# Two-layer trunk of mLSTM, band and memory attention with channel mixers

A Trainium2 kernel in Tile, and a series of changes to it. Each change is traced through the code, then its result is given.

The kernel holds 512 tokens of width 1024 transposed in eight `xT` tiles, keeps a DRAM copy in `xspill`, and runs two mixing layers with a channel mixer after each. Most fp32 operands are split into a high and a low F32R part, and `mm3` multiplies them by three matmuls that accumulate in PSUM. The opening projects the memory into keys and values for both layers and spills them to `spill`, from which `load_memory_kv` later reads them; inside `tc.manual_schedule` the TensorE, ScalarE and VectorE instructions keep the order of the code. SBUF tiles share slots by tag, for example 50 for `u`, and the eight PSUM banks are divided into three `mm`, three `sc` and two `tr`. The framework records every access to an SBUF, PSUM or DRAM tile and generates the waits from these records, while `pin` also fixes the issue order of chosen instructions.

## The inputs

The reference program's inputs, by name, type and shape:

~~~text
x: float32 [1, 512, 1024]
mem: float32 [1, 256, 1024]
norm_mix_g: float32 [2, 1024]
norm_ffn_g: float32 [2, 1024]
a_w_in: float32 [1, 1024, 3336]
a_gate_b: float32 [1, 8]
a_conv_w: float32 [1, 4, 1536]
a_conv_b: float32 [1, 1536]
a_head_g: float32 [1, 768]
a_w_out: float32 [1, 1024, 1024]
kv_norm_g: float32 [1024]
w_kv: float32 [1024, 1536]
b_w_in: float32 [1, 1024, 1024]
b_rel_bias: float32 [1, 12, 192]
b_w_out: float32 [1, 1024, 1024]
mem_w_kv: float32 [2, 1024, 512]
ffn_w_up: float32 [2, 1024, 5632]
ffn_conv_w: float32 [2, 3, 2816]
ffn_conv_b: float32 [2, 2816]
ffn_w_down: float32 [2, 2816, 1024]
final_g: float32 [1024]
~~~

## The kernel

This version passes the check below. Parts that the changes do not touch are left out, as marked.

~~~python
from contextlib import ExitStack
from itertools import islice
import concourse.bass as bass
import concourse.tile as tile
from concourse import mybir
from concourse._compat import with_exitstack
from concourse.masks import make_identity
F32 = mybir.dt.float32
F32R = mybir.dt.float32r
I32 = mybir.dt.int32
AF = mybir.ActivationFunctionType
ALU = mybir.AluOpType
AX = mybir.AxisListType
P = 128
D = 1024
S = 512
KT = D // P
TT = S // P
MEM = 256
AW = 768
AH = 4
DH = AW // AH
BH = 12
HD = 64
DFF = 2816
RW = 640
FT = DFF // P
EPS = 1e-6
NEG = -1e30
BIG = 3e38
VECS = (
# ... lines 32 to 35 left out
PLAIN, UNSCALED, GROUP, LAST = 5, 3, 4, 6
UNITS = {PLAIN - 1: (0, 1, 2, 3), 5: (None, 4), 6: (None, 5), 7: (None, 6), 8: (None, 7)}
UNITS.update((j, (2 * j - 10, 2 * j - 9)) for j in range(9, 21))
H = S // 2
def f(ap):
    return ap.bitcast(F32)
@with_exitstack
def trunk(
    ctx: ExitStack,
    tc: tile.TileContext,
    x,
    mem,
    vecs,
    a_w_in,
# ... lines 50 to 54 left out
    b_w_out,
    mem_w_kv,
    ffn_w_up,
    ffn_w_down,
    final_g,
    out,
):
    nc = tc.nc
    V, A, G = nc.vector, nc.scalar, nc.gpsimd
    cpool = ctx.enter_context(tc.tile_pool(name="cpool", bufs=1))
    pool = ctx.enter_context(tc.tile_pool(name="pool", bufs=1))
    psum = ctx.enter_context(tc.tile_pool(name="psum", bufs=1, space=bass.MemoryType.PSUM))
    HALF = 16
    sizes = {"u": (50, S), "pt": (2, 5 * S), "wr": (3, D), "t": (8, S), "wh2": (1, D), "wl2": (1, D), "rb": (3, S)}
    sizes.update({"bias": (4, S), "wl0": (1, D + HALF), "fl": (4, S), "s0": (6, 16), "wh0": (1, D + HALF)})
    sizes.update({"wl1": (1, D + HALF), "s1": (6, 16), "fh": (4, S), "wh1": (1, D + HALF), "s2": (14, 16)})
    bufs = {tag: n for tag, (n, _) in sizes.items()}
    pbufs = {"mm": 3, "sc": 3, "tr": 2}
    count = [0]
    dram = ctx.enter_context(tc.tile_pool(name="dram", bufs=1, space=bass.MemoryType.DRAM))
    def sb(tag, shape, dtype=F32):
        count[0] += 1
        return pool.tile(shape, dtype, tag=tag, name=f"{tag}{count[0]}", bufs=bufs[tag])
    def ps(tag):
        count[0] += 1
        return psum.tile([P, S], F32, tag=tag, name=f"p{tag}{count[0]}", bufs=pbufs[tag])
    for tag, (n, size) in sizes.items():
        pool.tile([P, size], F32, tag=tag, name=f"first_{tag}", bufs=n)
    smalls = [0]
    def small(n=4, dtype=F32):
        smalls[0] += 1
        i = smalls[0] % 26
        return sb("s0" if i < 6 else "s1" if i < 12 else "s2", [P, 16], dtype)[:, :n]
    ident = cpool.tile([P, P], F32, name="ident")
    make_identity(nc, ident)
    ones = cpool.tile([P, P], F32, name="ones")
    V.memset(ones, 1.0)
    onesr = cpool.tile([P, P], F32R, name="onesr")
    V.tensor_copy(onesr, ones)
    maskf = cpool.tile([P, P], F32, name="maskf")
# ... lines 95 to 99 left out
    eps = cpool.tile([P, 1], F32, name="eps")
    V.memset(eps, EPS)
    mcf = cpool.tile([P, 3, 2], F32, name="mcf")
    V.memset(mcf, 0.0)
# ... lines 104 to 108 left out
    HEADS = (slice(0, HD), slice(HD, P))
    pin = tc.keep_in_program_order
    def split(hi, lo, src, on_act=True, pinned=False):
        high = A.copy(hi, src) if on_act else V.tensor_copy(hi, src)
        low = V.tensor_tensor(out=lo, in0=src, in1=f(hi), op=ALU.subtract)
        if pinned:
            pin(high)
            pin(low)
    def load(src, a, b, extra=None):
        n = b + (extra.shape[-1] if extra is not None else 0)
        raw = sb("wr", [P, D])[:, : a * n].rearrange("p (a b) -> p a b", a=a)
        if isinstance(src, list):
            for i, one in enumerate(src):
                nc.sync.dma_start(raw[:, i, :], one)
        else:
            nc.sync.dma_start(raw[:, :, :b], src)
        if extra is not None:
            nc.sync.dma_start(raw[:, :, b:], extra)
        return raw
    turn = [0]
    def weight_tiles(a, b, block=None):
        i = turn[0] % 3 if block is None else block
        turn[0] = i + 1
        tiles = []
        for tag in ("wh", "wl"):
            t = sb(f"{tag}{i}", [P, D + HALF * (i < 2)], F32R)
            at = HALF if i < 2 and (block is None) == (tag == "wh") else 0
            tiles.append(t[:, at : at + a * b].rearrange("p (a b) -> p a b", a=a))
        return tiles
    def parts(raw, pinned=False, block=None):
        _, a, b = raw.shape
        hi, lo = weight_tiles(a, b, block)
        split(hi, lo, raw, pinned=pinned)
        return hi, lo
    def halves(raw):
        _, a, b = raw.shape
        return weight_tiles(a, b)
    def weights(*args):
        return parts(load(*args))
    def rows(w, c0, n, k0=0, k1=None):
        k1 = k1 if k1 is not None else w.shape[0] // P
        return w[k0 * P : k1 * P, c0 : c0 + n].rearrange("(k p) c -> p k c", p=P)
    def mm3(o, lh, ll, rh, rl, first, last, more=False):
        nc.tensor.matmul(o, lh, rh, start=first, stop=False, skip_group_check=more)
        nc.tensor.matmul(o, lh, rl, start=False, stop=False, skip_group_check=more)
        nc.tensor.matmul(o, ll, rh, start=False, stop=last, skip_group_check=more)
    def project(w, c0, act, tag="mm"):
        n = len(act)
        wh, wl = weights(rows(w, c0, P), n, P)
        o = ps(tag)
        for k in range(n):
            mm3(o, wh[:, k, :], wl[:, k, :], act[k][0], act[k][1], k == 0, k == n - 1)
            yield
        return o
    def run(gen):
        while True:
            try:
                next(gen)
            except StopIteration as end:
                return end.value
    def chain(*gens):
        for g in gens:
            yield from g
    def pair_of(a, b):
        first = yield from a
        second = yield from b
        return first, second
    def weave(job, filler, each, lead=0):
        due = lead
        for n in chain([0], job):
            due += each if n is None else each * n
            while due >= 1:
                due -= 1
                next(filler, None)
    def until(there, filler):
        while not there():
            next(filler)
    def rsqrt(y, v):
        n = v.shape[-1]
        yi = y.bitcast(I32)
        V.tensor_scalar(yi, v.bitcast(I32), 1, None, op0=ALU.logical_shift_right)
        V.tensor_scalar(yi, yi, -1, 0x5F3759DF, op0=ALU.mult, op1=ALU.add)
        t = small(n)
        for _ in range(3):
            V.tensor_mul(t, y, y)
            V.scalar_tensor_tensor(t, t, -0.5, v, op0=ALU.mult, op1=ALU.mult)
            V.scalar_tensor_tensor(y, t, 1.5, y, op0=ALU.add, op1=ALU.mult)
    def diagonal(c):
        cs = [small(TT, F32R) for _ in range(2)]
        split(*cs, c, on_act=False)
        dgs = []
        for c in cs:
            dg = sb("t", [P, S], F32R)
            V.tensor_tensor(
                out=dg.rearrange("p (a b) -> p a b", a=TT),
                in0=ident.unsqueeze(1).to_broadcast([P, TT, P]),
                in1=f(c).unsqueeze(2).to_broadcast([P, TT, P]),
                op=ALU.mult,
            )
            dgs.append(dg)
        return dgs
    def spread(dgs, tag):
        o = ps(tag)
        for i, dg in enumerate(dgs):
            nc.tensor.matmul(o, onesr, dg, start=i == 0, stop=i == 1)
        return o
    def logarithms():
        pin(A.preload_act_table_set("natural_log_exp_and_others"))
    class Norm:
        def __init__(self):
            self.acc = self.row = None
        def add(self, t):
            if self.acc is None:
                self.acc = sb("rb", [P, S])
                A.activation(self.acc, t, AF.Square)
            else:
                sq = sb("t", [P, S])
                A.activation(sq, t, AF.Square)
                V.tensor_add(self.acc, self.acc, sq)
        def finish(self):
            parts = [sb("t", [P, S], F32R) for _ in range(2)]
            split(*parts, self.acc)
            yield 7.4
            o = ps("sc")
            for i, part in enumerate(parts):
                nc.tensor.matmul(o, onesr, part, start=i == 0, stop=i == 1)
            v, r, t = sb("rb", [P, S]), sb("t", [P, S]), sb("t", [P, S])
            A.activation(t, o, AF.Ln, scale=1.0 / D, bias=eps)
            V.tensor_scalar(v, o, 1.0 / D, EPS, op0=ALU.mult, op1=ALU.add)
            A.activation(r, t, AF.Exp, scale=-0.5)
            A.activation(t, r, AF.Square)
            yield 4
            V.scalar_tensor_tensor(t, t, -0.5, v, op0=ALU.mult, op1=ALU.mult)
            self.row = sb("rb", [P, S])
            V.scalar_tensor_tensor(self.row, t, 1.5, r, op0=ALU.add, op1=ALU.mult)
        def scale(self, o):
            v, r, t, self.col = small(), small(), small(), small()
            V.tensor_scalar(v, o, 1.0 / D, EPS, op0=ALU.mult, op1=ALU.add)
            A.activation(t, o, AF.Ln, scale=1.0 / D, bias=eps)
            A.activation(r, t, AF.Exp, scale=-0.5)
            V.tensor_mul(t, r, r)
            V.scalar_tensor_tensor(t, t, -0.5, v, op0=ALU.mult, op1=ALU.mult)
            V.scalar_tensor_tensor(self.col, t, 1.5, r, op0=ALU.add, op1=ALU.mult)
        def diagonals(self):
            self.dg = diagonal(self.col)
        def spread(self):
            b = spread(self.dg, "sc")
            self.row = sb("rb", [P, S])
            V.tensor_copy(self.row, b)
    def scaled(t, g):
        hi, lo = sb("u", [P, S], F32R), sb("u", [P, S], F32R)
        A.activation(hi, t, AF.Copy, scale=g)
        V.scalar_tensor_tensor(lo, t, g, f(hi), op0=ALU.mult, op1=ALU.subtract)
        return hi, lo
    col = {}
    raw_vectors = {}
    def load_vectors(i, stage=None, copy=V.tensor_copy):
        n = sum(k for _, k in VECS[i])
        at = sum(k for group in VECS[:i] for _, k in group)
        if stage != 1:
            raw_vectors[i] = sb("t", [P, P])
            nc.sync.dma_start(raw_vectors[i][:n, :], vecs[at : at + n, :])
        if stage != 0:
            tp = ps("tr")
            nc.tensor.transpose(tp[:, :n], raw_vectors[i][:n, :], ident[:n, :n])
            cols = cpool.tile([P, n], F32, name=f"cols{i}")
            copy(cols, tp[:, :n])
            c = 0
            for name, k in VECS[i]:
                col[name] = cols[:, c : c + k]
                c += k
    gateb = cpool.tile([P, 2 * AH], F32, name="gateb")
    spill = [dram.tile([P, D], F32, name=f"memkv{l}") for l in range(2)]
    def two_rows():
        return sb("u", [P, S]).rearrange("p (a b) -> p a b", a=2)
    memr, kraw, vraw = ([two_rows() for _ in range(KT // 2)] for _ in range(3))
    for q in range(KT // 2 + 1):
        if q < KT // 2:
            nc.sync.dma_start(memr[q], mem[:, q * MEM : (q + 1) * MEM].rearrange("(m p) c -> p m c", p=P))
        if q:
            nc.sync.dma_start(vraw[q - 1], rows(mem_w_kv[0], MEM, MEM, 2 * q - 2, 2 * q))
        if q < KT // 2:
            nc.sync.dma_start(kraw[q], rows(mem_w_kv[0], 0, MEM, 2 * q, 2 * q + 2))
    xw = [sb("pt", [P, 5 * S]) for _ in range(2)]
    xr = [xw[T // 2][:, (T % 2) * D : (T % 2 + 1) * D] for T in range(TT)]
    kraw1 = [load(rows(mem_w_kv[1], 0, MEM, 4 * u, 4 * u + 4), 4, MEM) for u in range(2)]
    load_vectors(0, 0)
    for T in range(TT):
        nc.sync.dma_start(xr[T], x[T * P : (T + 1) * P, :])
    nc.sync.dma_start(gateb, bass.AP(tensor=a_gate_b.tensor, offset=a_gate_b.offset, ap=[[0, P], [1, 2 * AH]]))
    vraw1 = [load(rows(mem_w_kv[1], MEM, MEM, 4 * u, 4 * u + 4), 4, MEM) for u in range(2)]
    def key_products(os_, wh, wl, k0):
        for k in range(wh.shape[1]):
            for i, o in enumerate(os_):
                c = slice(i * P, (i + 1) * P)
                mm3(o, wh[:, k, c], wl[:, k, c], *memT[k0 + k], k0 + k == 0, k0 + k == KT - 1)
    def value_products(os_, wh, wl, k0):
        for k in range(wh.shape[1]):
            for m, o in enumerate(os_):
                lh, ll = (t[:, m * P : (m + 1) * P] for t in memT[k0 + k])
                mm3(o, lh, ll, wh[:, k, :], wl[:, k, :], k0 + k == 0, k0 + k == KT - 1)
    def value_products_by_parts(os_, wh, wl, k0):
        n = wh.shape[1]
        for part, w in ((0, wh), (1, wh), (0, wl)):
            for k in range(n):
                for m, o in enumerate(os_):
                    a = memT[k0 + k][part][:, m * P : (m + 1) * P]
                    first = k0 + k == 0 and part == 0 and w is wh
                    nc.tensor.matmul(o, a, w[:, k, :], start=first, stop=w is wl and k0 + k == KT - 1)
    kept = []
    def store():
        for o, t in kept:
            pin(G.dma_start(o, t))
        kept.clear()
    def keep(l, i, os_, copy=V.tensor_copy):
        t = sb("u", [P, S])
        for c, o in enumerate(os_):
            copy(t[:, c * MEM : (c + 1) * MEM], o)
        kept.append((spill[l][:, i * S : (i + 1) * S], t))
    def two_banks(*tags):
        return [ps(tag)[:, :MEM] for tag in tags]
    memT, xT = [], []
    norm = Norm()
    ss = small(2 * TT).rearrange("p (c t) -> p c t", c=2)
    def square(T, c, on_act):
        sq, xc, sm = sb("t", [P, S]), xr[T][:, c * S : (c + 1) * S], ss[:, c, T : T + 1]
        if on_act:
            A.activation(sq, xc, AF.Square, accum_out=sm)
        else:
            V.tensor_tensor_reduce(
                out=sq, in0=xc, in1=xc, scale=1.0, scalar=0.0, op0=ALU.mult, op1=ALU.add, accum_out=sm
            )
    def x_tile(j):
        tp = ps(("sc", "tr")[j % 2])
        for T in range(TT):
            nc.tensor.transpose(tp[:, T * P : (T + 1) * P], xr[T][:, j * P : (j + 1) * P], ident)
        xT.append(sb("fh" if j < KT // 2 else "fl", [P, S]))
        A.copy(xT[j], tp)
    acts, scaled_x = [], []
    xspill = dram.tile([KT, P, S], F32, name="xspill")
    def x_scaled(j):
        scaled_x.append(sb("t", [P, S]))
        pin(
            V.scalar_tensor_tensor(
                scaled_x[j], xT[j], col["gmix"][:, j : j + 1], norm.row, op0=ALU.mult, op1=ALU.mult
            )
        )
        acts.append((sb("u", [P, S], F32R), sb("u", [P, S], F32R)))
        A.copy(acts[j][0], scaled_x[j])
    def x_low(j):
        V.tensor_tensor(out=acts[j][1], in0=scaled_x[j], in1=f(acts[j][0]), op=ALU.subtract)
    def reload_x():
        for j in range(KT):
            xT[j] = sb("fh" if j < KT // 2 else "fl", [P, S])
            tc.keep_in_program_order(nc.sync.dma_start(xT[j], xspill[j]))
    def value_weights(hf, u):
        n = AW // 2
        ex = rows(a_w_in, 4 * AW, 2 * AH, 2 * u, 2 * u + 2) if hf else None
        return load(rows(a_w_in, 2 * AW + hf * n, n, 2 * u, 2 * u + 2), 2, n, ex)
    with tc.manual_schedule(engines={mybir.EngineType.PE, mybir.EngineType.Activation, mybir.EngineType.DVE}):
        logarithms()
        w = ps("mm")
        def warm(n):
            for _ in range(n):
                nc.tensor.matmul(w[:, :P], ones, ones, start=True, stop=True)
        def memory_rows(q, tag, ks):
            tp = ps(tag)
            for i in ks:
                for m in range(2):
                    nc.tensor.transpose(
                        tp[:, (2 * i + m) * P : (2 * i + m + 1) * P], memr[q][:, m, i * P : (i + 1) * P], ident
                    )
            return tp
        def high_low():
            return [sb("u", [P, S], F32R) for _ in range(2)]
        def halved(pair):
            return [t.rearrange("p (a b) -> p a b", a=2) for t in pair]
        warm(6)
        ko = two_banks("mm", "mm")
        kws = [halved(high_low()) for _ in range(KT // 2)]
        vws = [halved(high_low()) for _ in range(KT // 2)]
        parts_of = [high_low() for _ in range(KT // 2)]
        for hi, lo in parts_of:
            for i in range(2):
                memT.append((hi[:, i * MEM : (i + 1) * MEM], lo[:, i * MEM : (i + 1) * MEM]))
        (kh, kl), (hi, lo) = kws[0], parts_of[0]
        for i, tag in enumerate(("tr", "sc")):
            c = slice(i * MEM, (i + 1) * MEM)
            tp = memory_rows(0, tag, (i,))
            A.copy(hi[:, c], tp[:, c])
            if i:
                A.copy(kh[:, i, :], kraw[0][:, i, :])
                V.tensor_tensor(out=lo[:, c], in0=tp[:, c], in1=f(hi)[:, c], op=ALU.subtract)
            else:
                V.tensor_copy(kh[:, i, :], kraw[0][:, i, :])
            V.tensor_tensor(out=kl[:, i, :], in0=kraw[0][:, i, :], in1=f(kh)[:, i, :], op=ALU.subtract)
            if not i:
                V.tensor_tensor(out=lo[:, c], in0=tp[:, c], in1=f(hi)[:, c], op=ALU.subtract)
        split(*vws[0], vraw[0])
        warm(2)
        vo = two_banks("mm", "sc")
        for a, b in ((kh, memT[0][0]), (kl, memT[0][0]), (kh, memT[0][1])):
            for i, o in enumerate(ko):
                nc.tensor.matmul(o, a[:, 0, i * P : (i + 1) * P], b, start=a is kh and b is memT[0][0], stop=False)
        for q in range(KT // 2):
            if q:
                key_products(ko, *(t[:, :1, :] for t in kws[q]), 2 * q)
            if q < KT // 2 - 1:
                tp = memory_rows(q + 1, ("tr", "sc")[q % 2], range(2))
            key_products(ko, *(t[:, 1:, :] for t in kws[q]), 2 * q + 1)
            if q < KT // 2 - 1:
                split(*parts_of[q + 1], tp)
                split(*kws[q + 1], kraw[q + 1])
                split(*vws[q + 1], vraw[q + 1])
            else:
                kws1 = [parts(kraw1[0], block=0)]
                keep(0, 0, ko)
                kws1.append(parts(kraw1[1], block=1))
            value_products(vo, *vws[q], 2 * q)
        keep(0, 1, vo)
        ko = two_banks("mm", "mm")
        for u in range(2):
            key_products(ko, *kws1[u], 4 * u)
        for T in range(TT):
            square(T, 0, True)
            square(T, 1, T == 0)
        V.tensor_add(ss[:, 0, :], ss[:, 0, :], ss[:, 1, :])
        norm.scale(ss[:, 0, :])
        norm.diagonals()
        vws1 = [parts(vraw1[0])]
        x_tile(0)
        load_vectors(0, 1, A.copy)
        for j in range(1, KT):
            x_tile(j)
        for j in range(KT):
            pin(G.dma_start(xspill[j], xT[j]))
        store()
        norm.spread()
        vws1.append(halves(vraw1[1]))
        A.copy(vws1[1][0], vraw1[1])
        vo = two_banks("mm", "sc")
        value_products_by_parts(vo, *vws1[0], 0)
        keep(1, 0, ko, A.copy)
        raw = value_weights(1, 0)
        vw = [halves(raw)]
        A.copy(vw[0][0], raw)
        x_scaled(0)
        V.tensor_tensor(out=vws1[1][1], in0=vraw1[1], in1=f(vws1[1][0]), op=ALU.subtract)
        x_scaled(1)
        V.tensor_tensor(out=vw[0][1], in0=raw, in1=f(vw[0][0]), op=ALU.subtract)
        x_low(0)
        x_scaled(2)
        x_low(1)
        value_products_by_parts(vo, *vws1[1], 4)
        keep(1, 1, vo, A.copy)
        store()
    def head_queries(t, scale=1.0):
        qs, ls = ([sb("u", [P, S], F32R) for _ in range(2)] for _ in range(2))
        for h, r in enumerate(HEADS):
            G.memset(f(ls[h])[HEADS[1 - h], :], 0.0)
            A.activation(qs[h][r, :], t[r, :], AF.Copy, scale=scale)
            V.scalar_tensor_tensor(ls[h][r, :], t[r, :], scale, f(qs[h])[r, :], op0=ALU.mult, op1=ALU.subtract)
        for h, r in enumerate(HEADS):
            A.copy(qs[h][HEADS[1 - h], :], f(qs[h])[r, :])
        return qs, ls
    def head_keys(t):
        ks = [sb("u", [P, S], F32R) for _ in range(2)]
        for h, r in enumerate(HEADS):
            A.copy(ks[h][r, :], t[r, :])
            V.tensor_tensor(out=ks[h][HEADS[1 - h], :], in0=t[r, :], in1=f(ks[h])[r, :], op=ALU.subtract)
        return ks
    def head_scores(o, h, q, tsl, k, c, first, keys_first=False):
        for i, part in enumerate(q):
            a, b = part[h][:, tsl], k[h][:, c]
            if keys_first:
                a, b = b, a
            nc.tensor.matmul(o, a, b, start=first and i == 0, stop=i == 1)
    def load_memory_kv(l):
        raw = sb("wr", [P, D])
        nc.sync.dma_start(raw, spill[l])
        k = head_keys(raw[:, :S])
        vs = []
        for m in range(2):
            v = sb("u", [P, S], F32R).rearrange("p (h c) -> p h c", h=4)
            src = raw[:, S + m * MEM : S + (m + 1) * MEM].rearrange("p (h c) -> p h c", h=4)
            split(v[:, :, :HD], v[:, :, HD:], src)
            vs.append(v)
        return k, vs
    def values(outs):
        s, t = sb("t", [P, S]), sb("t", [P, S])
        for o, r in zip(outs, HEADS):
            A.copy(t[r, :], o[HD:, :])
            V.tensor_tensor(out=s[r, :], in0=o[:HD, :], in1=t[r, :], op=ALU.add)
        hi, lo = sb("u", [P, S], F32R), sb("u", [P, S], F32R)
        split(hi, lo, s)
        return hi, lo
    def queries(o, row):
        if row is None:
            return head_queries(o, HD**-0.5)
        q = sb("t", [P, S])
        V.scalar_tensor_tensor(q, o, HD**-0.5, row, op0=ALU.mult, op1=ALU.mult)
        return head_queries(q)
    def scores(outs, q, tsl, k, c):
        for h in range(2):
            head_scores(outs[h], h, q, tsl, k, c, True)
    def memory_attention(q, kv, hp, mixes):
# ... lines 515 to 519 left out
        def softmax(T2):
            ss = [ps("sc").rearrange("p (t m) -> p t m", t=2) for _ in range(2)]
            for i in range(2):
                T = 2 * T2 + i
                scores([s[:, i, :] for s in ss], q, slice(T * P, (T + 1) * P), k, slice(hp * MEM, (hp + 1) * MEM))
                yield
            for h in range(2):
                mx, sm = small(2), small(2)
                V.tensor_reduce(mx, ss[h], axis=AX.X, op=ALU.max, negate=True)
                e = sb("t", [P, S]).rearrange("p (t m) -> p t m", t=2)
                for i in range(2):
                    A.activation(e[:, i, :], ss[h][:, i, :], AF.Exp, bias=mx[:, i : i + 1], accum_out=sm[:, i : i + 1])
                V.reciprocal(sm, sm)
                for i in range(2):
# ... lines 534 to 536 left out
        def transposed(T2):
            for h in range(2):
                tp = ps("tr").rearrange("p (a t c) -> p a t c", a=2, t=2)
                for i in range(2):
                    for a in range(2):
                        nc.tensor.transpose(tp[:, a, i, :], es[T2, h][:, i, a * P : (a + 1) * P], ident)
                tsl = slice(2 * T2 * P, 2 * (T2 + 1) * P)
                split(pth[h][:, :, tsl], ptl[h][:, :, tsl], tp.rearrange("p a t c -> p a (t c)"))
                yield
        yield from softmax(0)
# ... lines 547 to 550 left out
        for h in range(2):
            o2 = ps("tr")
            outs.append(o2)
            for i, (a, p) in enumerate(((0, pth), (0, ptl), (1, pth), (1, ptl))):
                nc.tensor.matmul(o2, vs[a][:, 2 * hp + h, :], p[h][:, a, :], start=i == 0, stop=i == 3)
            yield
        mixes[6 + hp] = values(outs)
        yield
    class OutProjection:
        def __init__(self, w, mixes, *groups):
            self.w, self.mixes, self.o = w, mixes, {}
            self.groups, self.n = groups, [0] * len(groups)
        def part(self, g, *ks):
            j0, j1, tag = self.groups[g]
            if j0 not in self.o:
                self.o.update((j, ps(tag)) for j in range(j0, j1))
            cols = slice(j0 * P, j1 * P)
            wh, wl = weights([self.w[k * P : (k + 1) * P, cols] for k in ks], len(ks), (j1 - j0) * P)
            for i, k in enumerate(ks):
                self.n[g] += 1
                for j in range(j0, j1):
                    c = slice((j - j0) * P, (j - j0 + 1) * P)
                    mm3(self.o[j], wh[:, i, c], wl[:, i, c], *self.mixes[k], self.n[g] == 1, self.n[g] == KT)
                    yield
        def finish(self, gnames):
            logarithms()
            norm = Norm()
            acts = [[] for _ in gnames]
            for j in range(KT):
                o = self.o[j] if j in self.o else run(project(self.w, j * P, self.mixes))
                V.tensor_add(xT[j], xT[j], o)
                pin(G.dma_start(xspill[j], xT[j]))
                norm.add(xT[j])
                for a, g in zip(acts, gnames):
                    a.append(scaled(xT[j], g[:, j : j + 1]))
            return norm, acts
    class ChannelMixer:
        def __init__(self, l, act, norm, gain, beside):
            self.l, self.act, self.norm, self.gain, self.beside = l, act, norm, gain, beside
            self.w, self.fw, self.fb = ffn_w_up[l], col[f"fw{l}"], col[f"fb{l}"]
            self.hid, self.ready, self.down = [], [], {}
        def taps(self, j, acc, src):
            for c in (1, 0):
                n = 2 - c
                V.scalar_tensor_tensor(
                    acc[:, n:], src[:, : S - n], self.fw[:, c * FT + j : c * FT + j + 1], acc[:, n:],
                    op0=ALU.mult, op1=ALU.add,
                )
                yield
        def last_tap(self, j, acc, src):
            A.activation(
                acc, src, AF.Identity, scale=self.fw[:, 2 * FT + j : 2 * FT + j + 1], bias=self.fb[:, j : j + 1]
            )
        def keep(self, t):
            hi, lo = sb("u", [P, S], F32R), sb("u", [P, S], F32R)
            split(hi, lo, t)
            self.hid.append((hi, lo))
        def plain(self, j):
            scale = self.norm.row if j < UNSCALED else None
            act = self.act if j < UNSCALED else self.ready
            gate = project(self.w, DFF + j * P, act)
            up = project(self.w, j * P, act, "sc")
            if self.norm.row is None:
                both = pair_of(gate, up)
                weave(self.norm.finish(), both, 1)
                og, ou = yield from both
                scale = self.norm.row
            else:
                og = yield from gate
                ou = None
            acc = sb("t", [P, S])
            src = og
            if scale is not None:
                src = sb("t", [P, S])
                V.tensor_tensor(out=src, in0=og, in1=scale, op=ALU.mult)
            self.last_tap(j, acc, src)
            for _ in self.taps(j, acc, src):
                pass
            A.activation(acc, acc, AF.Silu)
            if scale is not None:
                V.tensor_mul(acc, acc, scale)
            if ou is None:
                ou = yield from up
            V.tensor_tensor(out=acc, in0=ou, in1=acc, op=ALU.mult)
            self.keep(acc)
        def forms(self):
            for j in range(KT):
                V.scalar_tensor_tensor(
                    xT[j], xT[j], self.gain[:, j : j + 1], self.norm.row, op0=ALU.mult, op1=ALU.mult
                )
                hi, lo = sb("u", [P, S], F32R), sb("u", [P, S], F32R)
                split(hi, lo, xT[j])
                self.ready.append((hi, lo))
                yield
            self.sums = []
            for k in range(KT // 2):
                b1, b2 = xT[k], xT[k + KT // 2]
                forms = []
                ta, tb = sb("t", [P, S]), sb("t", [P, S])
# ... lines 650 to 654 left out
                ):
                    V.tensor_tensor(out=o, in0=x, in1=y, op=ALU.subtract)
                for t in (ta, tb):
                    for h in (t[:, :H], t[:, H:]):
                        both = sb("u", [P, S], F32R)
                        split(both[:, :H], both[:, H:], h)
                        forms.append(both)
                self.sums.append(forms)
                yield
        def load_down(self, q):
            g, jj = divmod(q, KT // 2)
            return load(rows(ffn_w_down[self.l], 2 * jj * P, 2 * P, GROUP * g, GROUP * (g + 1)), GROUP, 2 * P)
        def down_products(self, u):
            g, j = divmod(u, KT)
            w = self.down[u // 2]
            o = ps("tr")
            c = slice(u % 2 * P, (u % 2 + 1) * P)
            for k in range(GROUP):
                mm3(o, w[0][:, k, c], w[1][:, k, c], *self.hid[GROUP * g + k], k == 0, k == GROUP - 1)
            return j, o
        def add(self, j, o):
            t = sb("t", [P, S])
            A.copy(t, o)
            G.dma_start(xspill[j], t, accum_op=ALU.add)
        def buffers(self):
            self.raw = sb("pt", [P, 5 * S])
            self.s = sb("pt", [P, 5 * S])
        def load_pair(self, j):
            k = (j % 2) * D
            gate = self.raw[:, k : k + D].rearrange("p (a b) -> p a b", a=KT)
            nc.sync.dma_start(gate, rows(self.w, DFF + j * P, P))
            return load(rows(self.w, j * P, P), KT, P), gate
        def products(self, o, w, act, first=False):
            n = KT // 2
            for k in range(n):
                mm3(o[:, :H], w[0][:, k], w[1][:, k], *act[k], first and k == 0, k == n - 1, True)
        def b(self, i, t):
            n = KT // 2
            return [tuple(x[:, t * H : (t + 1) * H] for x in p) for p in self.ready[i * n : (i + 1) * n]]
        def t(self, i):
            return [(p[i - 1][:, :H], p[i - 1][:, H:]) for p in self.sums]
# ... lines 696 to 714 left out
            def then(o, *names):
                for name in names if o is not None else ():
                    getattr(o, name)()
            def sum_products(o, r, w, i):
                self.products(r, w, self.t(i))
                A.copy(o, r[:, :H])
# ... lines 721 to 749 left out
    class Forms:
        def __init__(self, mixer, j):
            self.mixer = mixer
            self.units = UNITS.get(j, (None, None))
            self.up, self.gate = mixer.load_pair(j)
            self.o = {}
            self.raw_down = {u // 2: mixer.load_down(u // 2) for u in self.units if u is not None and u % 2 == 0}
            self.s13 = mixer.s[:, :D].rearrange("p (a b) -> p a b", a=KT)
            self.s24 = mixer.s[:, D : 2 * D].rearrange("p (a b) -> p a b", a=KT)
        def halves(self, t):
            n = KT // 2
            return t[:, :n], t[:, n:]
        def form(self, src):
            hi, lo = (sb(tag, [P, S], F32R).rearrange("p (a b) -> p a b", a=KT // 2) for tag in ("fh", "fl"))
            split(hi, lo, src)
            return hi, lo
        def sub(self, o, x, y, op=ALU.subtract):
            V.tensor_tensor(out=o, in0=x, in1=y, op=op)
        def sums(self):
            a21, a22 = self.halves(self.gate)
            s1, s2 = self.halves(self.s13)[0], self.halves(self.s24)[0]
            self.sub(s1, a21, a22, ALU.add)
            self.sub(s2, s1, self.halves(self.up)[0])
        def split_second(self):
            self.s2 = self.form(self.halves(self.s24)[0])
        def sum_third(self):
            self.sub(self.halves(self.s13)[1], self.halves(self.up)[0], self.halves(self.gate)[0])
        def split_up(self):
            self.a11, self.a12 = zip(*(self.halves(t) for t in parts(self.up, block=0)))
        def split_sums(self):
            self.s1, self.s3 = zip(*(self.halves(t) for t in parts(self.s13, block=1)))
        def sum_fourth(self):
            s2, s4 = self.halves(self.s24)
            self.sub(s4, self.halves(self.up)[1], s2)
        def split_down(self):
            for q, raw in self.raw_down.items():
                self.mixer.down[q] = parts(raw)
        def split_gate(self):
            self.a22 = self.form(self.halves(self.gate)[1])
        def split_fourth(self):
            self.s4 = self.form(self.halves(self.s24)[1])
        def down_products(self, i):
            if self.units[i] is not None:
                self.o[i] = self.mixer.down_products(self.units[i])
        def add_down(self, i):
            if self.units[i] is not None:
                self.mixer.add(*self.o[i])
    class Tail:
        def __init__(self, mixer, j):
            self.mixer, self.j = mixer, j
        def last_block(self):
            c = self.up[:, H:]
            V.tensor_tensor(out=c, in0=c, in1=self.r3[:, :H], op=ALU.add)
        def first_tap(self):
            self.acc = sb("t", [P, S])
            self.mixer.last_tap(self.j, self.acc, self.pre)
            self.taps = self.mixer.taps(self.j, self.acc, self.pre)
        def second_tap(self):
            next(self.taps)
        def third_tap(self):
            next(self.taps)
            A.activation(self.acc, self.acc, AF.Silu)
        def gated(self):
            V.tensor_tensor(out=self.acc, in0=self.up, in1=self.acc, op=ALU.mult)
        def split(self):
            self.mixer.keep(self.acc)
    def channel_mixer(l, act, norm, gain, beside):
# ... lines 817 to 836 left out
        return mixer.hid[FT - LAST :]
    def pair(t):
        return bass.AP(tensor=t.tensor, offset=t.offset, ap=[list(t.ap[0]), [DH + P, 2], [1, DH]])
    act = acts
    w_in = a_w_in
    ic = cpool.tile([P, TT, AH], F32, name="ic")
    lf = cpool.tile([P, TT, AH], F32, name="lf")
    gt = cpool.tile([P, TT, 2 * AH], F32, name="gt")
# ... lines 845 to 876 left out
    e, u, c, r = (cpool.tile([P, TT, AH], F32, name=f"gate{i}") for i in range(4))
    tot = cpool.tile([AH, 16], F32, name="tot")
    acol = cpool.tile([P, TT, AH], F32, name="acol")
    floor2 = cpool.tile([P, TT, AH], F32, name="floor2")
    NEXT = 4
    RO = [0, 512, 896, 1152, 1280]
    exponents = dram.tile([TT, AH, S], F32, name="exponents")
    order = [(h, s) for h in range(AH) for s in range(TT)]
    spreads = {}
    def spread_exponents(i):
        if i < len(order):
            h, s = order[i]
            row = exponents[s, h : h + 1, s * P :]
            spreads[h, s] = sb("bias", [P, S])[:, : S - s * P]
            src = bass.AP(tensor=row.tensor, offset=row.offset, ap=[[0, P], [1, S - s * P]])
            pin(G.dma_start(spreads[h, s], src))
# ... lines 893 to 975 left out
    hg = cpool.tile([P, 6], F32, name="hg")
    V.tensor_scalar(hg, col["hg"], 0.5, None, op0=ALU.mult)
    def o_tile(j):
        o = yield from project(w_in, 3 * AW + j * P, act)
        t = sb("u", [P, S])
        A.activation(t, o, AF.Tanh, scale=0.5)
        V.tensor_scalar(t, t, hg[:, j : j + 1], hg[:, j : j + 1], op0=ALU.mult, op1=ALU.add)
        return t
    qs, ks, og = [None] * 6, [None] * 6, [None] * 6
    def a_tiles(*js):
        for j in js:
            qs[j] = yield from qk_tile(j)
            ks[j] = yield from qk_tile(6 + j)
        for j in js:
            og[j] = yield from o_tile(j)
    memq = [None] * 2
    def a_memory_queries(hp):
        memq[hp] = queries((yield from project(w_in, 4 * AW + 2 * AH + hp * P, act)), None)
# ... lines 994 to 1018 left out
        def products(s):
            if not nums:
                nums.extend(ps("tr") for _ in range(2))
            for o, c in zip(nums, (3 * P, 2 * P) if odd else (0, P)):
                mm3(
                    o[:, s * P :], vh[hp][s][:, c : c + P], vl[hp][s][:, c : c + P],
                    pt[:, RO[s] : RO[s + 1]], pt[:, 1280 + RO[s] : 1280 + RO[s + 1]], s == 0, s == TT - 1,
                )
            yield
# ... lines 1028 to 1091 left out
    def bias_rows():
        i = len(reps)
        rep = dram.tile([P, RW], F32, name=f"rep{i}")
        src = bass.AP(tensor=b_rel_row.tensor, offset=b_rel_row.offset + i * RW, ap=[[0, P], [1, RW]])
        tc.keep_in_program_order(G.dma_start(rep, src))
        corner = bass.AP(tensor=rep.tensor, offset=rep.offset + P - 1 + S - HD, ap=[[RW - 1, HD], [1, HD]])
        tc.keep_in_program_order(G.dma_start(corner, maskf[HD:, :HD]))
        reps.append(rep)
    def more_rows():
        if len(reps) < BH:
            bias_rows()
# ... lines 1103 to 1118 left out
    def hi_at(pt, s, T, n=1):
        return pt[:, s * 640 + (T + 1) * P : s * 640 + (T + 1 + n) * P]
    def lo_at(pt, s, T, n=1):
        return pt[:, (3 - s) * 640 + (T - s) * P : (3 - s) * 640 + (T - s + n) * P]
    def blocks(pt, o, step, n):
        a = pt[:, o : o + P]
        return bass.AP(tensor=a.tensor, offset=a.offset, ap=[list(a.ap[0]), [step, n], [1, P]])
    def project_pair(j):
        def times_row(o):
            t = sb("t", [P, S])
            V.tensor_tensor(out=t, in0=o, in1=norm.row, op=ALU.mult)
            return t
# ... lines 1131 to 1200 left out
    def b_memory_queries(hp):
        memq[hp] = queries((yield from project(b_w_in, AW + hp * P, act)), norm.row)
# ... lines 1203 to 1229 left out
    def token_major(T, hf):
        tp = ps("tr")
        for i in range(4):
            nc.tensor.transpose(tp[:, i * P : (i + 1) * P], xT[4 * hf + i][:, T * P : (T + 1) * P], ident)
        xt[T][hf] = sb("u", [P, S])
        A.copy(xt[T][hf], tp)
    sums = [[] for _ in range(TT)]
    def add_squares(T, t):
        if len(sums[T]) == 1:
            V.tensor_scalar(sums[T][0], sums[T][0], 4.0 / D, 4 * EPS, op0=ALU.mult, op1=ALU.add)
        elif sums[T]:
            last = sums[T].pop()
            V.scalar_tensor_tensor(sums[T][0], last, 4.0 / D, sums[T][0], op0=ALU.mult, op1=ALU.add)
        sums[T].append(small(1))
        sq = sb("t", [P, S])
        A.activation(sq[:, : t.shape[-1]], t, AF.Square, accum_out=sums[T][-1])
# ... lines 1246 to 1317 left out
def kernel(**inputs):
# ... lines 1319 to 1323 left out
    for name, a in _layout(inputs).items():
        a = _np.ascontiguousarray(a)
        arrays[f"in_{name}_dram"] = a
        args.append(nc.dram_tensor(f"in_{name}_dram", a.shape, mybir.dt.from_np(a.dtype), kind="ExternalInput").ap())
    args.append(nc.dram_tensor("out_0_dram", (S, D), F32, kind="ExternalOutput").ap())
# ... lines 1329 to 1333 left out
~~~

## The check

Each version is built for the chip and then run in the instruction-level simulator with its race detector on. The run must end, and the outputs must be finite and agree with the reference within bounds. A version can fail by a data race (a PSUM bank conflict among them), a semaphore race, a deadlock, NaN or inf, wrong values, a read of memory that it has not written, or a refusal by the build. The simulator fills memory that was never written with NaN and refuses most reads of bytes that still belong to an earlier tile. Tile gives a tile its slot at its first write; tiles of one tag take their slots in the order in which the code first writes them, while other ready work may be reordered; a deadlock over slots is found when the kernel is built.

## Change 1, to the kernel above

~~~diff
--- before.py
+++ after.py
@@ -371,60 +371,34 @@
         def warm(n):
             for _ in range(n):
                 nc.tensor.matmul(w[:, :P], ones, ones, start=True, stop=True)
-        def memory_rows(q, tag, ks):
-            tp = ps(tag)
-            for i in ks:
-                for m in range(2):
-                    nc.tensor.transpose(
-                        tp[:, (2 * i + m) * P : (2 * i + m + 1) * P], memr[q][:, m, i * P : (i + 1) * P], ident
-                    )
-            return tp
-        def high_low():
-            return [sb("u", [P, S], F32R) for _ in range(2)]
-        def halved(pair):
-            return [t.rearrange("p (a b) -> p a b", a=2) for t in pair]
         warm(6)
-        ko = two_banks("mm", "mm")
-        kws = [halved(high_low()) for _ in range(KT // 2)]
-        vws = [halved(high_low()) for _ in range(KT // 2)]
-        parts_of = [high_low() for _ in range(KT // 2)]
-        for hi, lo in parts_of:
-            for i in range(2):
-                memT.append((hi[:, i * MEM : (i + 1) * MEM], lo[:, i * MEM : (i + 1) * MEM]))
-        (kh, kl), (hi, lo) = kws[0], parts_of[0]
-        for i, tag in enumerate(("tr", "sc")):
-            c = slice(i * MEM, (i + 1) * MEM)
-            tp = memory_rows(0, tag, (i,))
-            A.copy(hi[:, c], tp[:, c])
-            if i:
-                A.copy(kh[:, i, :], kraw[0][:, i, :])
-                V.tensor_tensor(out=lo[:, c], in0=tp[:, c], in1=f(hi)[:, c], op=ALU.subtract)
-            else:
-                V.tensor_copy(kh[:, i, :], kraw[0][:, i, :])
-            V.tensor_tensor(out=kl[:, i, :], in0=kraw[0][:, i, :], in1=f(kh)[:, i, :], op=ALU.subtract)
-            if not i:
-                V.tensor_tensor(out=lo[:, c], in0=tp[:, c], in1=f(hi)[:, c], op=ALU.subtract)
-        split(*vws[0], vraw[0])
-        warm(2)
+        ko, kws, vws = two_banks("mm", "mm"), [], []
+        for q in range(KT // 2 + 1):
+            if q < KT // 2:
+                tp = ps(("tr", "sc")[q % 2])
+                for i in range(2):
+                    for m in range(2):
+                        nc.tensor.transpose(
+                            tp[:, (2 * i + m) * P : (2 * i + m + 1) * P], memr[q][:, m, i * P : (i + 1) * P], ident
+                        )
+                hi, lo = sb("u", [P, S], F32R), sb("u", [P, S], F32R)
+                split(hi, lo, tp)
+                for i in range(2):
+                    memT.append((hi[:, i * MEM : (i + 1) * MEM], lo[:, i * MEM : (i + 1) * MEM]))
+                kws.append([sb("u", [P, S], F32R).rearrange("p (a b) -> p a b", a=2) for _ in range(2)])
+                split(*kws[q], kraw[q])
+            if q == 0:
+                warm(3)
+            if q:
+                key_products(ko, *kws[q - 1], 2 * (q - 1))
         vo = two_banks("mm", "sc")
-        for a, b in ((kh, memT[0][0]), (kl, memT[0][0]), (kh, memT[0][1])):
-            for i, o in enumerate(ko):
-                nc.tensor.matmul(o, a[:, 0, i * P : (i + 1) * P], b, start=a is kh and b is memT[0][0], stop=False)
-        for q in range(KT // 2):
-            if q:
-                key_products(ko, *(t[:, :1, :] for t in kws[q]), 2 * q)
-            if q < KT // 2 - 1:
-                tp = memory_rows(q + 1, ("tr", "sc")[q % 2], range(2))
-            key_products(ko, *(t[:, 1:, :] for t in kws[q]), 2 * q + 1)
-            if q < KT // 2 - 1:
-                split(*parts_of[q + 1], tp)
-                split(*kws[q + 1], kraw[q + 1])
-                split(*vws[q + 1], vraw[q + 1])
-            else:
-                kws1 = [parts(kraw1[0], block=0)]
+        for u in range(4):
+            vws.append([sb("u", [P, S], F32R).rearrange("p (a b) -> p a b", a=2) for _ in range(2)])
+            split(*vws[u], vraw[u])
+            if u == 0:
                 keep(0, 0, ko)
-                kws1.append(parts(kraw1[1], block=1))
-            value_products(vo, *vws[q], 2 * q)
+            value_products(vo, *vws[u], 2 * u)
+        kws1 = [parts(w, block=u) for u, w in enumerate(kraw1)]
         keep(0, 1, vo)
         ko = two_banks("mm", "mm")
         for u in range(2):
~~~

The opening memory phase becomes one loop of transposes, splits and key products, followed by a loop of value products, with the kws1 splits after both. Two things are to be checked: whether the mm and sc banks of w, tp, ko and vo are released before their next first write in each engine's fixed order, and whether every memT, kws and vws part is written before its matmul.

`w` and the two `ko` tiles take the three `mm` banks. The four `tp` tiles alternate over two `tr` and two of the three `sc` banks, so none waits. `vo` needs one `mm` and one `sc` bank. The `sc` bank is the third, still unused. The `mm` bank is that of `w`, whose last writer is `warm(3)` at q = 0, earlier on TensorE. The second `ko` takes the banks of the first, released by the copies of `keep(0, 0, ko)`; these wait for the key products and for earlier VectorE instructions, all of which precede them. Each release thus depends on earlier lines, and the fixed engine orders close no circle.

At trip q, four transposes fill columns 0 to 511 of `tp`, and `split` then fills `hi` and `lo`, which become `memT[2q]` and `memT[2q+1]`. `key_products` at trip q reads `kws[q - 1]` and `memT[2q-2]`, `memT[2q-1]`, all written one trip before. The value loop runs after all eight `memT` entries exist and splits `vws[u]` ahead of its product. The `u` tiles still take at most 46 of 50 slots by the opening's end, so no part waits for a slot.

Verdict: it passes the check.

Result: the version passed the check.

## Change 2, to the kernel above

~~~diff
--- before.py
+++ after.py
@@ -459,9 +459,8 @@
         x_low(0)
         x_scaled(2)
         x_low(1)
-        value_products_by_parts(vo, *vws1[1], 4)
+        value_products(vo, *vws1[1], 4)
         keep(1, 1, vo, A.copy)
-        store()
     def head_queries(t, scale=1.0):
         qs, ls = ([sb("u", [P, S], F32R) for _ in range(2)] for _ in range(2))
         for h, r in enumerate(HEADS):
~~~

The second half of the last value product uses value_products instead of value_products_by_parts, and the store() after the last keep is removed. Two things are to be checked: whether the tiles that the two keep(1, ...) calls append to kept reach spill[1] before load_memory_kv reads it, and whether vo accumulates all its products in the new order with vws1[1] fully written first.

`keep` copies two banks into a `u` tile and then only appends a pair to the Python list `kept`. The DMA is issued by `store()`, in `pin(G.dma_start(o, t))`. The `store()` that stays stands before `norm.spread()`. There `kept` holds two pairs, from `keep(0, 0, ko)` and `keep(0, 1, vo)`; both go to `spill[0]`, and the list is cleared. `keep(1, 0, ko, A.copy)` and `keep(1, 1, vo, A.copy)` append afterwards, and the call that followed them is the line removed. Their two tiles are filled, but no DMA carries either half to `spill[1]`, the tile named `memkv1`.

`vo` is started at `k0` 0 by the by-parts call. At `k0` 4, `value_products` passes a false start, adds three matmuls per bank for each k, and stops at k = 7. `A.copy(vws1[1][0], vraw1[1])` and the subtraction into `vws1[1][1]` both precede it, so this place holds.

`load_memory_kv(1)` then runs `nc.sync.dma_start(raw, spill[l])` over 128 by 1024 elements that have no writer to wait for. The simulator holds NaN in all of them; a chip would deliver whatever HBM contained.

Verdict: it produces NaN or inf.

Result: the version produced NaN or inf.

~~~text
NonfiniteError: memkv1_108 has 131072 nan elements, 100%
~~~

## Change 3, on top of change 1

~~~diff
--- before.py
+++ after.py
@@ -242,13 +242,10 @@
             self.row = sb("rb", [P, S])
             V.scalar_tensor_tensor(self.row, t, 1.5, r, op0=ALU.add, op1=ALU.mult)
         def scale(self, o):
-            v, r, t, self.col = small(), small(), small(), small()
+            v = small()
             V.tensor_scalar(v, o, 1.0 / D, EPS, op0=ALU.mult, op1=ALU.add)
-            A.activation(t, o, AF.Ln, scale=1.0 / D, bias=eps)
-            A.activation(r, t, AF.Exp, scale=-0.5)
-            V.tensor_mul(t, r, r)
-            V.scalar_tensor_tensor(t, t, -0.5, v, op0=ALU.mult, op1=ALU.mult)
-            V.scalar_tensor_tensor(self.col, t, 1.5, r, op0=ALU.add, op1=ALU.mult)
+            self.col = small()
+            rsqrt(self.col, v)
         def diagonals(self):
             self.dg = diagonal(self.col)
         def spread(self):
@@ -279,18 +276,18 @@
                 c += k
     gateb = cpool.tile([P, 2 * AH], F32, name="gateb")
     spill = [dram.tile([P, D], F32, name=f"memkv{l}") for l in range(2)]
-    def two_rows():
-        return sb("u", [P, S]).rearrange("p (a b) -> p a b", a=2)
-    memr, kraw, vraw = ([two_rows() for _ in range(KT // 2)] for _ in range(3))
-    for q in range(KT // 2 + 1):
-        if q < KT // 2:
-            nc.sync.dma_start(memr[q], mem[:, q * MEM : (q + 1) * MEM].rearrange("(m p) c -> p m c", p=P))
-        if q:
-            nc.sync.dma_start(vraw[q - 1], rows(mem_w_kv[0], MEM, MEM, 2 * q - 2, 2 * q))
-        if q < KT // 2:
-            nc.sync.dma_start(kraw[q], rows(mem_w_kv[0], 0, MEM, 2 * q, 2 * q + 2))
+    def two_rows(w, c0, u):
+        t = sb("u", [P, S]).rearrange("p (a b) -> p a b", a=2)
+        nc.sync.dma_start(t, rows(w, c0, MEM, 2 * u, 2 * u + 2))
+        return t
+    memr, kraw = [], []
+    for q in range(KT // 2):
+        memr.append(sb("u", [P, S]).rearrange("p (m c) -> p m c", m=2))
+        nc.sync.dma_start(memr[q], mem[:, q * MEM : (q + 1) * MEM].rearrange("(m p) c -> p m c", p=P))
+        kraw.append(two_rows(mem_w_kv[0], 0, q))
     xw = [sb("pt", [P, 5 * S]) for _ in range(2)]
     xr = [xw[T // 2][:, (T % 2) * D : (T % 2 + 1) * D] for T in range(TT)]
+    vraw = [two_rows(mem_w_kv[0], MEM, u) for u in range(4)]
     kraw1 = [load(rows(mem_w_kv[1], 0, MEM, 4 * u, 4 * u + 4), 4, MEM) for u in range(2)]
     load_vectors(0, 0)
     for T in range(TT):
@@ -307,24 +304,11 @@
             for m, o in enumerate(os_):
                 lh, ll = (t[:, m * P : (m + 1) * P] for t in memT[k0 + k])
                 mm3(o, lh, ll, wh[:, k, :], wl[:, k, :], k0 + k == 0, k0 + k == KT - 1)
-    def value_products_by_parts(os_, wh, wl, k0):
-        n = wh.shape[1]
-        for part, w in ((0, wh), (1, wh), (0, wl)):
-            for k in range(n):
-                for m, o in enumerate(os_):
-                    a = memT[k0 + k][part][:, m * P : (m + 1) * P]
-                    first = k0 + k == 0 and part == 0 and w is wh
-                    nc.tensor.matmul(o, a, w[:, k, :], start=first, stop=w is wl and k0 + k == KT - 1)
-    kept = []
-    def store():
-        for o, t in kept:
-            pin(G.dma_start(o, t))
-        kept.clear()
     def keep(l, i, os_, copy=V.tensor_copy):
         t = sb("u", [P, S])
         for c, o in enumerate(os_):
             copy(t[:, c * MEM : (c + 1) * MEM], o)
-        kept.append((spill[l][:, i * S : (i + 1) * S], t))
+        G.dma_start(spill[l][:, i * S : (i + 1) * S], t)
     def two_banks(*tags):
         return [ps(tag)[:, :MEM] for tag in tags]
     memT, xT = [], []
@@ -366,7 +350,6 @@
         ex = rows(a_w_in, 4 * AW, 2 * AH, 2 * u, 2 * u + 2) if hf else None
         return load(rows(a_w_in, 2 * AW + hf * n, n, 2 * u, 2 * u + 2), 2, n, ex)
     with tc.manual_schedule(engines={mybir.EngineType.PE, mybir.EngineType.Activation, mybir.EngineType.DVE}):
-        logarithms()
         w = ps("mm")
         def warm(n):
             for _ in range(n):
@@ -415,13 +398,12 @@
         for j in range(1, KT):
             x_tile(j)
         for j in range(KT):
-            pin(G.dma_start(xspill[j], xT[j]))
-        store()
+            G.dma_start(xspill[j], xT[j])
         norm.spread()
         vws1.append(halves(vraw1[1]))
         A.copy(vws1[1][0], vraw1[1])
         vo = two_banks("mm", "sc")
-        value_products_by_parts(vo, *vws1[0], 0)
+        value_products(vo, *vws1[0], 0)
         keep(1, 0, ko, A.copy)
         raw = value_weights(1, 0)
         vw = [halves(raw)]
@@ -433,9 +415,8 @@
         x_low(0)
         x_scaled(2)
         x_low(1)
-        value_products_by_parts(vo, *vws1[1], 4)
+        value_products(vo, *vws1[1], 4)
         keep(1, 1, vo, A.copy)
-        store()
     def head_queries(t, scale=1.0):
         qs, ls = ([sb("u", [P, S], F32R) for _ in range(2)] for _ in range(2))
         for h, r in enumerate(HEADS):
~~~

The opening drops its table preload, computes self.col with rsqrt, regroups the loads, issues spill and xspill writes unpinned at once, and uses value_products throughout, deleting store and value_products_by_parts. Two things are to be checked: whether the unpinned spill and xspill writes stay ordered against later reads, writes and slot reuse, and whether later small() tiles, one place earlier in their rotation, still get free slots.

`G.dma_start(xspill[j], xT[j])` reads a tile that `A.copy(xT[j], tp)` filled, and the write in `keep` reads a `u` tile after both copies. `spill` and `xspill` are `dram.tile`s, so the reads in `load_memory_kv` and `reload_x` and the later write in `finish` wait for these DMAs. Issue order would not give that: the Trainium skill (DMA: Bandwidth & Descriptors) lets only the completion semaphore order two DMAs. `fh` and `fl` have four slots each, all filled by `xT`. A tile of `reload_x` waits for a release that counts the spill DMA among its accessors, and that DMA reads only what `x_tile` wrote. `u` takes at most 46 of 50 slots.

`small()` gives 6, 6 and 14 of any 26 consecutive calls to tags of 6, 6 and 14 slots, whatever the phase. Three calls in `scale` in place of four leave later tiles equally far apart. `ss`, held across it, is last read when `v` is written.

Three Newton steps shrink a 3.5% seed error below fp32 rounding. The opening's remaining activations are copies and `Square`, for which the build places any needed table load.

Verdict: it passes the check.

Result: the version passed the check.

## Change 4, on top of change 3

~~~diff
--- before.py
+++ after.py
@@ -304,6 +304,19 @@
             for m, o in enumerate(os_):
                 lh, ll = (t[:, m * P : (m + 1) * P] for t in memT[k0 + k])
                 mm3(o, lh, ll, wh[:, k, :], wl[:, k, :], k0 + k == 0, k0 + k == KT - 1)
+    def value_products_by_parts(os_, wh, wl, k0):
+        n = wh.shape[1]
+        for part, w in ((0, wh), (1, wh), (0, wl)):
+            for k in range(n):
+                for m, o in enumerate(os_):
+                    a = memT[k0 + k][part][:, m * P : (m + 1) * P]
+                    first = k0 + k == 0 and part == 0 and w is wh
+                    nc.tensor.matmul(o, a, w[:, k, :], start=first, stop=w is wl and k0 + k == KT - 1)
+    kept = []
+    def store():
+        for o, t in kept:
+            pin(G.dma_start(o, t))
+        kept.clear()
     def keep(l, i, os_, copy=V.tensor_copy):
         t = sb("u", [P, S])
         for c, o in enumerate(os_):
@@ -381,7 +394,7 @@
             if u == 0:
                 keep(0, 0, ko)
             value_products(vo, *vws[u], 2 * u)
-        kws1 = [parts(w, block=u) for u, w in enumerate(kraw1)]
+        kws1 = [parts(w) for w in kraw1]
         keep(0, 1, vo)
         ko = two_banks("mm", "mm")
         for u in range(2):
~~~

The kws1 splits take their weight tiles from the turn counter instead of a given block, and definitions of value_products_by_parts, kept and store are added. Two things are to be checked: whether weight_tiles, with block None, picks slots and HALF offsets that keep kws1 inside its wh and wl tiles, and whether turn then gives vws1 and vw slots whose earlier tiles can be released.

`turn` starts at 0, and the two `kws1` splits are the first calls of `weight_tiles`, so `i` is 0 and then 1, and `turn` ends at 2. With `block` None, `(block is None) == (tag == "wh")` is true for `wh`, which gets offset 16, and false for `wl`, which gets 0. For i below 2 a tile has `D + HALF` = 1040 columns. Each weight needs 4 × 256 = 1024, so `wh` uses 16 to 1039 and `wl` uses 0 to 1023. `split` fills exactly the views that `key_products` reads, and no product reads columns 0 to 15 of these two `wh` tiles.

`parts(vraw1[0])` then takes i = 2, where 1024 columns at offset 0 fill the tile exactly. `halves(vraw1[1])` takes 3 % 3 = 0. The single slots of `wh0` and `wl0` belong to `kws1[0]`, last read by the key products at `k0` 0, earlier in the code. `vw` takes i = 1 with 2 × 392 = 784 columns, after the key products at `k0` 4 have released `kws1[1]`. Neither release waits for a later line. The added definitions alone emit no instruction.

Verdict: it passes the check.

Result: the version passed the check.
